# A change to a kernel

A Trainium2 kernel in raw Bass. Each change is traced through the code before it is run; then its result is given, and at the end why.

## The inputs

From the reference program:

~~~python
D_MODEL = 1024
BATCH = 1
SEQ = 512
DEPTH = 2
HEAD_DIM = 64
ATTN_HEADS = 8
ATTN_KV_HEADS = 2
ATTN_GROUP = ATTN_HEADS // ATTN_KV_HEADS
WINDOW = 128
ATTN_BLOCK = 128
ROPE_THETA = 10000.0
RET_HEADS = 4
RET_DK = 64
RET_DV = 64
RET_CHUNK = 128
GLA_HEADS = 4
GLA_DK = 32
GLA_DV = 64
GLA_CHUNK = 64
GLA_GATE_RANK = 16
GLA_GATE_NORMALIZER = 16.0
EPS = 1e-6
ATTN_W = ATTN_HEADS * HEAD_DIM
RET_W = RET_HEADS * RET_DV
GLA_W = GLA_HEADS * GLA_DV
D_MIX = ATTN_W + RET_W + GLA_W
IN_SIZES = (
    ATTN_HEADS * HEAD_DIM, ATTN_KV_HEADS * HEAD_DIM, ATTN_KV_HEADS * HEAD_DIM, ATTN_W,
    RET_HEADS * RET_DK, RET_HEADS * RET_DK, RET_HEADS * RET_DV, RET_W,
    GLA_HEADS * GLA_DK, GLA_HEADS * GLA_DK, GLA_HEADS * GLA_DV, GLA_W,
    GLA_GATE_RANK,
)
D_IN = sum(IN_SIZES)
IN_SPLITS = [int(s) for s in np.cumsum(IN_SIZES)[:-1]]
Q_BLOCK = 128
LN_EPS = 1e-5
RMS_EPS = 1e-5
N_BUCKETS = 32
MAX_DISTANCE = 2048
N_BIAS_COLS = 16
A_HEADS = 4
A_QK = 64
A_V = 128
D_V = 64
def setup_inputs(seed=0):
    out = dict(first_inputs(seed))
    for name, value in second_inputs(seed + 1).items():
        if name != "x":
            out[name + "_2"] = value
    return out
def setup_inputs(seed=0):
    import zlib
    import numpy as np
    out = dict(_drawn_inputs(seed))
    spreads = {}
    factors = {'pre_norm_gain': 3.238,
     'post_norm_gain': 5.763,
     'attn_sinks': 8.0,
     'gla_gate_b': 8.0,
     'gla_norm_gain': 7.901,
     'ev_lambda_2': 3.077,
     'ev_subln_2': 8.0,
     'od_cmp_pe_2': 7.821,
     'od_q_norm_2': 8.0,
     'od_kv_norm_2': 8.0,
     'ffn_conv_b_2': 8.0}
    for name, (base, spread) in spreads.items():
        noise = np.random.default_rng([zlib.crc32(name.encode()), seed]).standard_normal(out[name].shape)
        drawn = base * np.exp(spread * noise) if base else spread * noise
        out[name] = jnp.asarray(drawn.astype(out[name].dtype))
    for name, factor in factors.items():
        out[name] = (out[name] * factor).astype(out[name].dtype)
    return out
~~~

## The kernel

This version passes the check below. Parts that the changes do not touch are left out, as marked.

~~~python
from contextlib import ExitStack
import numpy as np
import concourse.bass as bass
from concourse import mybir
F32 = mybir.dt.float32
F32R = mybir.dt.float32r
I32 = mybir.dt.int32
ACT = mybir.ActivationFunctionType
ALU = mybir.AluOpType
AX = mybir.AxisListType
P = 128
T = 512
# ... lines 13 to 15 left out
KD = D // P
# ... lines 17 to 24 left out
TILE = T * 4
HSPAN = 896
BUCKETS = 32
WIDEST = 1280
NTILES = 34
# ... lines 30 to 37 left out
VEC_LEN = int(VEC_AT[-1])
# ... lines 39 to 79 left out
class Side:
    def __init__(self):
        self.given, self.taken, self.last = {}, {}, None
        self.job = self.seg = self.turn = self.group = self.sq = self.step = 0
        self.emptied = {"act": 0, "dve": 0}
        self.first = self.depth = self.base = 0
    def signals(self, sem):
        self.given[id(sem)] = self.given.get(id(sem), 0) + 1
        self.last = (sem, self.given[id(sem)])
        return sem
    def after(self, sem, n=1):
        self.taken[id(sem)] = self.taken.get(id(sem), 0) + n
        return self.taken[id(sem)]
    def emptied_by(self, by):
        self.emptied[by] += 1
        self.job += 1
    def begins(self, depth, base=0):
        self.first, self.depth, self.base = self.job, depth, base
    def bank(self):
        return self.base + (self.job - 1 - self.first) % self.depth
def build(nc, io, cst, out, stop=None):
    ctx = ExitStack()
    with ctx:
        ends = {"end": -(-nc.sbuf_base // 32) * 32}
# ... lines 104 to 106 left out
        def split(name, tiles, offset):
            return nc.alloc_sbuf_tensor_at(name, [P, tiles, T], F32R, offset=offset)
        X = sb("X", [KD, T])
        H = sb("H", [KD, T])
        Z = sb("Z", [NTILES, T])
        BIAS = sb("BIAS", [8 * HSPAN])
        RING = sb("RING", [2 * SLOTS, 8, P])
        S = sb("S", [2, WIDEST])
        E = sb("E", [2, WIDEST])
        ends["end"] += 64
# ... lines 117 to 122 stand in the diff
        WLO = [nc.alloc_sbuf_tensor_at(f"WLO{i}", [P, 8, P], F32R, offset=ends["RING"] + (SLOTS + 2 * i + 1) * 2 * TILE)
               for i in range(2)]
        MROPE = sb("MROPE", [2, T])
        MATS = sb("MATS", [8, P])
        SMALL = sb("SMALL", [1000])
        VECTORS = [[(0, 8, io["c"].rearrange("o (k p) -> (o k) p", p=P)),
# ... lines 129 to 140 left out
        VEC = sb("VEC", [366])
        TINY = sb("TINY", [160])
        RS = sb("RS", [T])[:, :]
        PS = ctx.enter_context(nc.psum_tensor("PS", [P, 8, T], F32))
        SCR = nc.dram_tensor("bias_vectors", [16, VEC_LEN], F32, kind="Internal").ap()
        IDN, STACK, ROT32, ONES_D, ONES_64, ONES_128, ONES_384, ONES_256 = (MATS[:, i, :] for i in range(8))
        EPS6, EPS5, ONE = TINY[:, 0:1], TINY[:, 1:2], TINY[:, 2:3]
# ... lines 148 to 159 left out
        QG, KVG, SUBG = VEC[:, 120:123], VEC[:, 123:125], VEC[:, 125:126]
# ... lines 161 to 181 left out
        CAUSAL = SMALL[:, 0:512]
        KCT = SMALL[:, 512:574]
# ... lines 184 to 191 stand in the diff
        SQM2 = STAT[:, 2:5:2, :]
        MEAN_PS, MSQ_PS = PS[:, 4, :], PS[:, 5, :]
        RT = S[:, 1, 512:1024]
        NORM_SQ, NORM_RS = Z[:, 20:25, :], Z[:, 25:27, :]
        HALVES = [STAT[:, i, :] for i in range(4)]
# ... lines 197 to 207 left out
        HOT_CUTS = [(c, min(T, VEC_LEN - c)) for c in range(0, VEC_LEN, T)]
# ... lines 209 to 215 left out
        WSPLIT = ends["RING"] + SLOTS * 2 * TILE
# ... lines 217 to 223 left out
        ET_SLOTS = [spare(f"ETW{i}", WSPLIT + i * TILE, [4, P])[:, :, :] for i in range(8)] \
# ... lines 225 to 228 left out
        pe_step, act_step, dve_step = sem("pe_step"), sem("act_step"), sem("dve_step")
# ... lines 230 to 239 left out
        w_hi, w_split, w_used, hi_ready, lo_ready = (sem(n) for n in ("w_hi", "w_split", "w_used", "hi_ready", "lo_ready"))
        acc_ready, acc_free_act, acc_free_dve = sem("acc_ready"), sem("acc_free_act"), sem("acc_free_dve")
        at_scores, at_free, at_max, at_exp, at_probs, at_turned, at_turn_free, at_values, at_mixed = (
            sem(f"at_{n}") for n in ("scores", "free", "max", "exp", "probs", "turned", "turn_free", "values", "mixed"))
        sq_ready, sq_used, rstd_ready, normed = sem("sq_ready"), sem("sq_used"), sem("rstd_ready"), sem("normed")
# ... lines 245 to 256 left out
        def at(part, d0):
            return (d0,) + part[1:]
        def job(kind, chunks, src, dst, how="copy", by="act", m=P, **more):
            return dict(kind=kind, chunks=chunks, src=src, dst=dst, how=how, by=by, m=m, **more)
        def feat(w, c0, src, dst, m=P, nk=KD, **more):
            chunks = [[cols(w, c0, m, k0, min(8, nk - k0))] for k0 in range(0, nk, 8)]
            return job("F", chunks, src, dst, m=m, **more)
# ... lines 264 to 276 left out
        def turned_jobs(jobs):
            return followed(jobs, lambda j: dict(kind="V", chunks=[], of=j, by="act", how=j.get("late", "turned"),
                                                 to=j.get("to", j["dst"])))
        def turned_halves(jobs, cos, sin):
            return followed([dict(j, how="halves") for j in jobs],
                            lambda j: dict(kind="N", chunks=[], of=j, cos=cos, sin=sin, by="dve", how="turn"))
        def with_rope(jobs, rot, cos, sin):
# ... lines 284 to 289 stand in the diff
            if s in ("proj", "out", "odd_out"):
                return [H[:, k, :] for k in range(KD)]
            if s == "even_out":
                return [H[:, k, :] for k in range(6)]
            if s in ("even_in", "odd_in", "up", "store"):
                return [X[:, k, :] for k in range(KD)]
            return [z(CQ + k) for k in range(5)] if s == "odd_up" else []
# ... lines 297 to 310 left out
        def first_jobs(l):
# ... lines 312 to 321 left out
            jobs += [feat(w, 768 + 128 * i, src, z(AG + i), how="silu") for i in range(4)]
            jobs += [feat(w, 2048 + 128 * i, src, z(RG + i), how="silu") for i in range(2)]
            jobs += [feat(w, 2816 + 128 * i, src, z(GG + i), how="silu") for i in range(2)]
            return jobs
# ... lines 326 to 332 stand in the diff
            jobs = [feat(w, 128 * i, src, z(QA + i)) for i in range(4)]
            jobs += [feat(w, 512 + 128 * i, src, z(KA + i)) for i in range(4)]
            jobs += turned_jobs([feat(w, 1024 + 128 * i, src, z(VA + i)) for i in range(4)])
            for br in range(3):
                jobs += [feat(w, 1536 + 768 * br + 128 * i, src, z(BQ + 2 * br + i)) for i in range(2)]
# ... lines 338 to 341 left out
        def odd_jobs():
# ... lines 343 to 353 left out
            turned = dict(kind="R", chunks=[], of=stacked, rot=ROT32, cos=MROPE[:, 0, :], sin=MROPE[:, 1, :], by="dve")
            cq = [feat(w, 1304 + 128 * i, src, z(CQ + i), square=i) for i in range(3)]
            ckv = [feat(w, 1688 + 128 * i, src, z(CKV + i), square=3 + i) for i in range(2)]
            windows, normed = (dict(kind="N", chunks=[], of=j, by="dve", how=how) for j, how in ((cv, "windows"), (ckv[1], "norms")))
            sums = [dict(kind="Q", chunks=[], by="act", how="rstd", first=a, n=n, ones=ones)
# ... lines 359 to 406 left out
        def unit(groups, turns, values, dst, scale, joint=False, diff=False, gates=None, late=False):
            c, side, at = 0, any(g["side"] for g in groups), 0
# ... lines 409 to 421 left out
        def group(q, k, n, bias, side=False):
# ... lines 423 to 443 left out
        def even_units():
            got = []
            for h0 in (0, 2):
                for b in UNIT_BLOCKS:
                    n = (b + 1) * B
                    bias = back(BFULL4[:, h0:h0 + 2, :], b * B + 127, n)
                    groups = [group([[half(QA + 2 * m + h0 // 2, h, b * B, B)] for h in range(2)],
                                    [[half(KA + 2 * m + h0 // 2, h, 0, n)] for h in range(2)], n, bias) for m in range(2)]
                    turns = fours([(a, kb * B, B) for kb in range(b + 1) for a in range(2)])
                    values = [(a, ztok(VA + h0 + a, kb, 0, P)) for kb in range(b + 1) for a in range(2)]
                    got.append(unit(groups, turns, values, H[:, h0:h0 + 2, b * B:b * B + B], 64 ** -0.5, diff=True))
            for t in range(2):
                for b in UNIT_BLOCKS:
                    groups, turns, values, c = [], [], [], 0
# ... lines 458 to 470 left out
        def odd_units():
            got = []
            for t in range(4):
                g = t // 2
                for b in UNIT_BLOCKS:
# ... lines 476 to 480 left out
                    bias = back(BFULL8[:, 2 * t:2 * t + 2, :], B * b + 511, n)
                    groups += [group(q, [[Z[r, kt + (g + a) % 2, 0:n]] for a, r in enumerate(rows)], n, bias) for kt in (SK, WK)]
                    values = [(a, VC[:, g, :]) for a in range(2)]
                    turns = []
# ... lines 485 to 492 left out
            for t in range(4):
                for b in UNIT_BLOCKS:
                    n = (b + 1) * B
                    r0 = [32 * ((2 * t + a) % 4) for a in range(2)]
                    q = [[half(QN + t, a, b * B, B), Z[r0[a]:r0[a] + 32, QR + t // 2, b * B:b * B + B]] for a in range(2)]
                    k = [[half(KN + t, a, 0, n), Z[r0[a]:r0[a] + 32, KR, 0:n]] for a in range(2)]
                    bias = back(CAUSAL, b * B + 127, n).unsqueeze(1).broadcast_to([P, 2, n])
                    turns = fours([(a, kb * B, B) for kb in range(b + 1) for a in range(2)])
# ... lines 501 to 508 stand in the diff
            for u in UNITS["even_mix"] + UNITS["odd_mix"]:
                u["n"], n_unit = n_unit, n_unit + 1
# ... lines 511 to 516 left out
                    seen.append(n_free)
                n_max += u["side"] + 1 if not u["joint"] else 1
                n_exp += len(u["softmaxes"])
                n_prob += len(u["softmaxes"]) if not u["diff"] else 4
                n_value += 2
# ... lines 522 to 533 stand in the diff
        else:
            stages += [("store", 0)]
        def jobs_of(s, l):
            plans = {"mix": lambda: mod_steps(l), "proj": lambda: first_jobs(l),
                     "out": lambda: out_jobs(io["w_out"][l], 8, "copy"), "even_in": even_jobs,
                     "even_out": lambda: out_jobs(io["ev_w_out_2"][0], 6, "res"),
                     "odd_in": odd_jobs, "odd_up": mla_jobs,
                     "odd_out": lambda: out_jobs(io["od_w_out_2"][0], 8, "res"),
                     "up": lambda: up_jobs(l), "down": lambda: down_jobs(l)}
# ... lines 543 to 555 stand in the diff
            return sum(KD - 2 for t, _ in stages[:stages.index((s, l))] if t in TAILS + ("mod",))
        def reused(base, k):
            return base + max(1, k - 2)
# ... lines 559 to 585 left out
        def _(pool):
# ... lines 587 to 610 left out
        def _(sp):
# ... lines 612 to 652 left out
        def _(pe):
            me = Side()
            mm = nc.tensor.matmul
# ... lines 656 to 665 left out
            def done(ins):
# ... lines 667 to 673 left out
            def products(bank, i2, i, k, last, src):
                hi, lo = src(k)
# ... lines 676 to 678 left out
            def first_two(jobs, n, lag, at_step, also):
                banks, at = [begin(j["by"]) for j in jobs], at_split[0]
# ... lines 681 to 713 left out
            def linear(jobs, n_inputs, tail=None, meet=None, lag=LAG, at_step=None, also=None):
# ... lines 715 to 718 left out
                for j in jobs:
# ... lines 720 to 741 left out
                    elif j["kind"] == "F":
                        k, total = 0, sum(parts[0][2] for parts in j["chunks"])
                        for parts in j["chunks"]:
                            nk, i2 = parts[0][2], at_split[0] % 2
# ... lines 746 to 763 left out
                    elif j["kind"] == "G":
                        w, nk = slot(j["chunks"][0])
# ... lines 766 to 772 left out
                    elif j["kind"] == "C":
                        if j["kv"] == 0 and j["h"] == 0:
                            pe.wait_ge(cmp_ready, me.after(cmp_ready))
                        for a, parts in enumerate(j["chunks"]):
                            w, nk = slot(parts)
# ... lines 778 to 780 left out
                    elif j["kv"] == 0:
                        w, nk = slot(j["chunks"][0])
                        for i in range(2):
                            ins = mm(bank[:, 0:62], w[:, i, :], H1[:, i, :], start=(i == 0), stop=(i == 1))
                    else:
                        w, nk = slot(j["chunks"][0])
# ... lines 787 to 796 left out
            def attention(units):
# ... lines 798 to 806 left out
                def turn(u, i):
                    if i == 0:
                        pe.wait_ge(at_probs, u["probs"])
                    at = u["turn"] + i
                    if at:
                        pe.wait_ge(at_turn_free, at)
                    buf = SE[u["n"] % 4]
                    for x, (a, c, w) in enumerate(u["turns"][i]):
                        c += a * u["width"]
                        ins = nc.tensor.transpose(PS[0:w, 6, x * B:x * B + B], buf[:, c:c + w], IDN)
                    ins.then_inc(at_turned, 1)
                def values(u):
                    pe.wait_ge(at_turn_free, u["turned"])
                    if u["n"]:
                        pe.wait_ge(at_mixed, u["n"])
                    blocks = [(ET_SLOTS[(u["turn"] + i) % 10][0:w, x, :]) for i, four in enumerate(u["turns"])
                              for x, (a, c, w) in enumerate(four)]
                    last = len(blocks) - 2
                    for a in range(2) if u["diff"] else [None]:
                        for i, ((b, v), probs) in enumerate(zip(u["values"], blocks)):
                            if a is not None and b != a:
                                continue
                            out = PS[:, 7, b * B:b * B + B] if u["diff"] else PS[64 * b:64 * b + 64, 7, 0:B]
# ... lines 830 to 835 stand in the diff
                    groups = units[i + 1]["groups"] if i + 1 < n else []
                    for x in range(max(len(turns), len(groups))):
                        if x < len(turns):
                            turn(units[i - 3], x)
                        if x < len(groups):
# ... lines 841 to 846 stand in the diff
                    u = todo[i]
                    if n0 + i:
                        pe.wait_ge(swa_free, n0 + i)
                    for a in range(2):
                        mm(PS[:, a, 0:u["n"]], u["q"][a], u["k"][a], start=True, stop=True).then_inc(swa_scores, 1)
                def turn(i):
# ... lines 853 to 1029 left out
            def gla_head_sums(squares, l):
                pe.wait_ge(mod_added, group_count(l, len(GROUPS[l]) - 1))
                for i in range(2):
                    pe.wait_ge(sq_ready, squares + i + 1)
                    mm(PS[:, 6 + i, :], ONES_64, GLA_SQ[:, i, :], start=True, stop=True).then_inc(gla_sums, 1)
            def mixers(l):
# ... lines 1036 to 1038 left out
                for _ in range(MIX_SLOTS):
                    next(window)
                    next(state)
# ... lines 1042 to 1048 stand in the diff
                if s == "mod":
                    pe.wait_ge(first_in, C_IN)
                    bank = begin("act")
                    done(nc.tensor.transpose(bank[:, 0:56], VROWS[0:56, 0:P], IDN[0:56, 0:56]))
# ... lines 1053 to 1124 left out
        def _(act):
# ... lines 1126 to 1129 left out
            def take():
                me.emptied_by("act")
                act.wait_ge(acc_ready, me.job)
                return PS[:, me.bank(), :]
            def square(dst, src, k, used):
                if k >= 2:
                    act.wait_ge(*used)
                fn(dst, src, ACT.Square).then_inc(me.signals(sq_ready), 1)
            def rstd(dst, src, eps):
                fn(dst, src, ACT.Ln, bias=eps).then_inc(me.signals(act_step), 1)
                act.wait_ge(*me.last)
                fn(dst, dst, ACT.Exp, scale=-0.5).then_inc(me.signals(rstd_ready), 1)
            def shifted(tiles, bias, split=True):
                for k, t in enumerate(tiles):
                    act.wait_ge(normed, me.after(normed))
                    fn(HI[:, k, :] if split else t, t, ACT.Identity, bias=bias(k), scale=1.0).then_inc(me.signals(hi_ready), 1)
# ... lines 1146 to 1156 stand in the diff
                                            ap=[[1, P], [VEC_LEN, view.shape[1]], [1, view.shape[2]]])) \
                    .then_inc(bias_in, 16)
            n_bias, n_hi, at_split, chunks = [0], [0], [0], split_chunks()
            def weights(upto):
                while n_hi[0] < min(upto, len(chunks)):
                    raw, landed, _, _ = chunks[n_hi[0]]
# ... lines 1163 to 1165 left out
                    fn(WHI[n_hi[0] % 2][:, 0:raw.shape[1], :], raw, ACT.Copy).then_inc(w_hi, 1)
# ... lines 1167 to 1172 left out
            def linear(jobs, l, tail=None, late=None, hold=False, early=False):
                n, upto = 0, at_split[0] + sum(len(j["chunks"]) for j in jobs if j["kind"] == "F") if hold else len(chunks)
                weights(at_split[0] + 1)
                for i, j in enumerate(jobs):
# ... lines 1177 to 1210 left out
                    elif how == "halves":
                        if n_halves[0] >= 4:
                            act.wait_ge(halves_used, n_halves[0] - 3)
                        to = HALVES[n_halves[0] % 4]
# ... lines 1215 to 1252 left out
                    elif how == "vc":
                        fn(VC, bank[0:31, 0:128].rearrange("p (g d) -> p g d", g=2), ACT.Copy) \
                            .then_inc(me.signals(acc_free_act), 1)
                    elif how == "conv":
                        fn(GPAD[:, n % 2, 2:T + 2], bank, ACT.Copy).then_inc(me.signals(acc_free_act), 1)
                        n += 1
                weights(min(at_split[0] + 2, upto))
                if tail is not None and jobs[0]["how"] == "res":
                    act.wait_ge(mean_kept, me.after(mean_kept))
                    fn(MEAN2, MEAN, ACT.Square).then_inc(me.signals(mean_sq), 1)
# ... lines 1263 to 1268 left out
            def attention(units):
                def exp(u, i):
                    if i == 0:
                        act.wait_ge(at_max, u["maxima"])
                    a, c, w, at = u["softmaxes"][i]
                    c += a * u["width"]
                    x = SE[u["n"] % 4][:, c:c + w]
                    fn(x, x, ACT.Exp, bias=UNIT_MAX[u["n"] % 2][:, at:at + 1], scale=1.0,
                        accum_out=UNIT_DEN[u["n"] % 3][:, at:at + 1]).then_inc(at_exp, 1)
                def collect(u, i):
                    four, at = u["turns"][i], u["turn"] + i
                    w = four[0][2]
                    act.wait_ge(at_turned, at + 1)
                    if at >= 10:
                        act.wait_ge(at_values, OWNER[at - 10]["done"])
                    fn(ET_SLOTS[at % 10][0:w, 0:len(four), :],
                        PS[0:w, 6, 0:len(four) * B].rearrange("p (x q) -> p x q", x=len(four)), ACT.Copy) \
                        .then_inc(at_turn_free, 1)
                def mixed(u):
# ... lines 1288 to 1297 stand in the diff
                        if x < len(exps):
# ... lines 1299 to 1304 stand in the diff
                def exps(i):
                    n = todo[i]["n"] + 1
                    act.wait_ge(swa_max, n0 + i + 1)
                    for a in range(2):
                        at = 2 * (i % 3) + a
                        fn(pair_e(i % 3, a, n), PAIR_S[:, i % 3, a, 0:n], ACT.Exp, bias=NMAX[:, at:at + 1], scale=1.0,
                            accum_out=DEN[:, at:at + 1]).then_inc(me.signals(swa_exp), 1)
# ... lines 1312 to 1316 left out
                def mixed(i):
                    t, b = todo[i]["t"], todo[i]["b"]
                    act.wait_ge(swa_values, 2 * (n0 + i + 1))
                    fn(H[:, t, b * B:b * B + B], PS[:, 5, 0:B], ACT.Copy).then_inc(me.signals(swa_mixed), 1)
                def normalise(i):
                    n, r = todo[i]["n"], i % 3
                    act.wait_ge(swa_recip, n0 + i + 1)
                    for a in range(2):
                        e = pair_e(r, a, n)
                        fn(e, e, ACT.Copy, scale=RDEN[:, 2 * r + a:2 * r + a + 1]).then_inc(me.signals(swa_probs), 1)
# ... lines 1327 to 1418 left out
            def ret_squares():
                for t in range(2):
                    act.wait_ge(*me.last)
                    fn(RET_SQ[:, t, :], H[:, 4 + t, :], ACT.Square).then_inc(me.signals(sq_ready), 1)
            def ret_rstd():
                for t in range(2):
                    fn(RET_RS[:, t, :], take(), ACT.Ln, bias=EPS6).then_inc(me.signals(acc_free_act), 1)
                act.wait_ge(*me.last)
                fn(RET_RS, RET_RS, ACT.Exp, scale=-0.5).then_inc(me.signals(rstd_ready), 1)
            def gla_rstd(l):
                act.wait_ge(*me.last)
                act.preload_act_table(ACT.Ln)
                for t in range(2):
                    fn(GLA_SQ[:, t, :], H[:, 6 + t, :], ACT.Square).then_inc(me.signals(sq_ready), 1)
                act.wait_ge(gla_sums, 2 * (l + 1))
# ... lines 1434 to 1459 stand in the diff
                    hankel(BFULL8, 0, 0, 0)
                if s == "mod":
                    for c0, n, src in VECTORS[0]:
# ... lines 1463 to 1472 left out
                    fn(VEC[:, 0:56], bank[:, 0:56], ACT.Copy).then_inc(me.signals(acc_free_act), 1)
# ... lines 1474 to 1500 left out
                if s == "prenorm":
                    for k in range(KD):
                        act.wait_ge(normed, me.after(normed))
# ... lines 1504 to 1512 left out
                elif s == "store":
                    shifted(inputs_of(s), lambda k: LNB[:, 3, k:k + 1], False)
                    for k in range(KD):
                        me.emptied_by("act")
                        act.wait_ge(acc_ready, me.job)
                        fn(XIN[:, :, k * P:k * P + P], PS[:, k % 4, :].rearrange("p (b f) -> p b f", b=NB), ACT.Copy) \
                            .then_inc(me.signals(row_ready), 1)
                elif s != "mod":
                    if s == "proj":
# ... lines 1522 to 1527 stand in the diff
                           (HEADS_OF[s, l], n_lows) if (s, l) in HEADS_OF else None, s in HOLDS, s in HOLDS + ("odd_in",))
                    n_lows += len(inputs_of(s))
                if s == "even_in":
                    act.wait_ge(side_dve, me.after(side_dve))
                    act.wait_ge(*me.last)
                    fn(LTMP[:, 2:4], LTMP[:, 0:2], ACT.Exp).then_inc(me.signals(side_act), 1)
# ... lines 1534 to 1539 left out
        def _(dve):
            me = Side()
            tt, ts, stt = nc.vector.tensor_tensor, nc.vector.tensor_scalar, nc.vector.scalar_tensor_tensor
            def take():
                me.emptied_by("dve")
                dve.wait_ge(acc_ready, me.job)
                return PS[:, me.bank(), :]
# ... lines 1547 to 1572 left out
            def turned_by_halves(j):
                d, to = j["of"]["dst"], HALVES[n_halves[0] % 4]
# ... lines 1575 to 1577 left out
                tt(to, to, j["sin"], ALU.mult).then_inc(me.signals(dve_step), 1)
                tt(d, d, j["cos"], ALU.mult).then_inc(me.signals(dve_step), 1)
                dve.wait_ge(*me.last)
                if "swapped" in j["of"]:
                    for a in range(2):
                        r, o = slice(64 * a, 64 * a + 64), slice(64 - 64 * a, 128 - 64 * a)
                        tt(j["of"]["swapped"][o, :], d[r, :], to[r, :], ALU.add).then_inc(me.signals(dve_step), 1)
                    dve.wait_ge(*me.last)
                tt(d, d, to, ALU.add).then_inc(me.signals(halves_used), 1)
            n_halves = [0]
            def squared(n, squares):
                dve.wait_ge(sq_ready, squares + n)
# ... lines 1590 to 1594 left out
                    dve.sem_inc(sum_ready, 1)
            def rstd_known():
                dve.wait_ge(rstd_ready, me.after(rstd_ready))
# ... lines 1598 to 1607 stand in the diff
                for k in range(KD + 1):
                    if k < KD:
                        if k >= N_CENTRED:
                            centred(k)
                        dve.wait_ge(*me.last)
                        stt(X[:, k, :], X[:, k, :], LNG[:, n, k:k + 1], RS, ALU.mult, ALU.mult) \
                            .then_inc(me.signals(normed), 1)
# ... lines 1615 to 1617 left out
            def weights(upto):
                while n_lo[0] < min(upto, len(chunks)):
                    raw, i2 = chunks[n_lo[0]][0], n_lo[0] % 2
                    nk = raw.shape[1]
                    n_lo[0] += 1
                    dve.wait_ge(w_hi, n_lo[0])
                    tt(WLO[i2][:, 0:nk, :], raw, WHI[i2][:, 0:nk, :], ALU.subtract).then_inc(me.signals(w_split), 1)
# ... lines 1625 to 1673 left out
            def attention(units):
# ... lines 1675 to 1701 left out
                def normalise(u):
# ... lines 1703 to 1716 left out
                    if u["diff"]:
# ... lines 1718 to 1722 left out
                        for a in range(2):
                            e0, e1 = (buf[:, a * u["width"] + m * w:a * u["width"] + m * w + w] for m in range(2))
                            stt(e0, e0, rden[:, 2 * a:2 * a + 1], e1, ALU.mult, ALU.add).then_inc(me.signals(at_probs), 1)
                        return
# ... lines 1727 to 1738 stand in the diff
                def scaled(i):
                    u, r = todo[i], i % 3
# ... lines 1741 to 1760 left out
            def state_lane(l):
# ... lines 1762 to 1915 left out
                for t in range(2):
# ... lines 1917 to 1919 left out
                    tt(H[:, 6 + t, :], H[:, 6 + t, :], z(GG + t), ALU.mult).then_inc(me.signals(normed), 1)
# ... lines 1921 to 1923 left out
            def mixers(l):
                window, state = swa_lane(l), state_lane(l)
                next(state)
                for _ in range(MIX_SLOTS):
                    next(window)
                    next(state)
# ... lines 1930 to 1942 stand in the diff
                nc.vector.tensor_copy(z(29), z(22).bitcast(I32)).then_inc(me.signals(dve_step), 1)
                for n in range(2):
                    r, c, turns = z(23 + 3 * n), z(24 + 3 * n), z(25 + 3 * n)
# ... lines 1946 to 1948 left out
                    ts(turns, r, float(1 / (2 * np.pi)), whole, ALU.mult, ALU.add).then_inc(me.signals(dve_step), 1)
                    dve.wait_ge(*me.last)
                    ts(turns, turns, whole, None, ALU.subtract).then_inc(me.signals(dve_step), 1)
                    for part in parts:
                        dve.wait_ge(*me.last)
                        stt(r, turns, -part, r, ALU.mult, ALU.add).then_inc(me.signals(dve_step), 1)
                    dve.wait_ge(*me.last)
                    ts(r, r, 3.1415925, -3.1415925, ALU.min, ALU.max).then_inc(me.signals(dve_step), 1)
                    dve.wait_ge(*me.last)
                    stt(c, r, -1.0, r, ALU.mult, ALU.min) \
                        .then_inc(me.signals(dve_step), 1)
# ... lines 1960 to 1966 stand in the diff
                    nc.vector.memset(SEL, 0.0).then_inc(me.signals(dve_step), 1)
                    dve.wait_ge(*me.last)
# ... lines 1969 to 1972 left out
                    nc.vector.memset(EPS5, 1e-5).then_inc(me.signals(dve_step), 1)
# ... lines 1974 to 1976 left out
                    for k in range(KD):
                        bank = take()
                        nc.vector.tensor_copy(X[:, k, :], bank).then_inc(me.signals(acc_free_dve), 1)
                        if k >= 2:
                            dve.wait_ge(sq_ready, k)
# ... lines 1982 to 2029 left out
                else:
# ... lines 2031 to 2035 left out
                    if s == "proj":
                        nc.vector.memset(z(GAT), 1.0).then_inc(me.signals(gates_open), 1)
                        for k in range(KD + 1):
                            if k < KD:
                                dve.wait_ge(*me.last)
                                stt(H[:, k, :], X[:, k, :], GA[:, k:k + 1], RS, ALU.mult, ALU.mult) \
                                    .then_inc(me.signals(normed), 1)
# ... lines 2043 to 2046 left out
                    elif s == "even_in":
                        dve.wait_ge(*me.last)
                        tt(GB, MOD[1][:, 16:24], POSTG[:, 1, :], ALU.mult).then_inc(me.signals(dve_step), 1)
                        for k in range(KD + 1):
                            if k < KD:
                                dve.wait_ge(*me.last)
                                stt(z(k), z(k), GB[:, k:k + 1], RS, ALU.mult, ALU.mult).then_inc(me.signals(dve_step), 1)
                                dve.wait_ge(*me.last)
                                tt(X[:, k, :], X[:, k, :], z(k), ALU.add).then_inc(me.signals(normed), 1)
                            if k:
# ... lines 2057 to 2062 stand in the diff
                    linear(jobs_of(s, l), l, squares_before(s, l) if s in TAILS else None, s in HOLDS)
                    if s not in TAILS + HOLDS:
                        weights(at_split[0] + 2)
# ... lines 2066 to 2069 left out
                    elif s in TAILS:
# ... lines 2071 to 2077 left out
                        tt(RS, MSQ_PS, MEAN2, ALU.subtract).then_inc(me.signals(var_ready), 1)
# ... lines 2079 to 2105 left out
def kernel(**inputs):
# ... lines 2107 to 2110 left out
    for name in _INS:
        a = np.ascontiguousarray(inputs[name])
        arrays["in_" + name] = a
        io[name] = nc.dram_tensor("in_" + name, a.shape, mybir.dt.from_np(a.dtype), kind="ExternalInput").ap()
# ... lines 2115 to 2121 left out
~~~

## The check

Each version is built for the chip and then run in the instruction-level simulator with its race detector on. The run must end, and the outputs must be finite and agree with the reference within bounds. A version can fail by a data race, a semaphore race, a deadlock, NaN or inf, wrong values, a read of memory that it has not written, or a refusal by the build. The simulator fills memory that was never written with NaN and refuses most reads of bytes that still belong to an earlier tile.

## Change 1, to the kernel above

~~~diff
--- before.py
+++ after.py
@@ -117,6 +117,7 @@
         ET = sb("ET", [2, WIDEST // B, B])
         HI = split("HI", 8, ends["E"] + 2 * TILE)
         LO = split("LO", 8, ends["H"])
+        HI_MIXED = split("HI_MIXED", 8, ends["Z"])
         HIDDEN = split("HIDDEN", 2 * NF, ends["Z"])
         WHI = [nc.alloc_sbuf_tensor_at(f"WHI{i}", [P, 8, P], F32R, offset=ends["RING"] + (SLOTS + 2 * i) * 2 * TILE)
                for i in range(2)]
@@ -184,8 +185,7 @@
         VC = SMALL[0:31, 576:704].rearrange("p (g d) -> p g d", g=2)
         H1 = SMALL[:, 704:828].rearrange("p (h c) -> p h c", h=2)
         GATES = SMALL[:, 860:956]
-        SQ4 = S.rearrange("p a t -> p (a t)")[:, 0:2048].rearrange("p (a t) -> p a t", a=4)
-        RS4 = ET.rearrange("p a b q -> p (a b q)")[:, 0:2048].rearrange("p (a t) -> p a t", a=4)
+        SQ4, RS4 = Z[:, 8:12, :], Z[:, 30:34, :]
         STAT = S.rearrange("p a t -> p (a t)").rearrange("p (a t) -> p a t", a=5)
         SQS, XSUM, SQSUM, MEAN2 = STAT[:, 0:2, :], STAT[:, 2, :], STAT[:, 3, :], STAT[:, 4, :]
         MEAN = STAT[:, 3, :]
@@ -284,6 +284,8 @@
             return followed(jobs, lambda j: dict(kind="R", chunks=[], of=j, rot=rot, cos=cos, sin=sin, by="dve"))
         def src(k):
             return HI[:, k, :], LO[:, k, :]
+        def mixed_src(k):
+            return HI_MIXED[:, k, :], LO[:, k, :]
         def hidden(k):
             return HIDDEN[:, k, :], HIDDEN[:, NF + k, :]
         def inputs_of(s):
@@ -326,7 +328,7 @@
         def out_jobs(w, nk, how):
             if how == "copy":
                 return [feat(w, 128 * n, src, z(n), nk=nk, n=n) for n in range(KD)]
-            return [feat(w, 128 * n, src, X[:, n, :], nk=nk, how="res", by="dve", n=n) for n in range(KD)]
+            return [feat(w, 128 * n, mixed_src, X[:, n, :], nk=nk, how="res", by="dve", n=n) for n in range(KD)]
         QA, KA, VA, BQ, BK, BV = 0, 4, 8, 12, 18, 24
         def even_jobs():
             w = io["ev_w_in_2"][0]
@@ -501,8 +503,15 @@
                     values = [(a, ztok(MV + t, kb, 64 * a, 64)) for kb in range(b + 1) for a in range(2)]
                     got.append(unit([group(q, k, n, bias)], turns, values, H[:, 4 + t, b * B:b * B + B], 96 ** -0.5))
             return got
+        SUMS_AT = 11
+        LOWS_AT = {True: {17: (0, 1, 2, 3, 4)},
+                   False: {22: (0,), 23: (1,), 24: (2,), 25: (3,), 28: (4,), 32: (5,), 33: (6,)}}
+        HIGHS_AT = {True: {18: (0, 1), 19: (2, 3), 20: (4,)},
+                    False: {21: (0,), 22: (1,), 23: (2,), 24: (3,), 26: (4,), 30: (5,), 34: (6,)}}
         UNITS = {"even_mix": even_units(), "odd_mix": odd_units()}
-        OWNER = []
+        OWNER, TURN_BANK = [], []
+        def turns_collected(at):
+            return max((n + 1 for n in range(at) if TURN_BANK[n] == TURN_BANK[at]), default=0)
         def count_units():
             n_unit = n_score = n_free = n_max = n_exp = n_prob = n_value = 0
             mains, sides = [], []
@@ -522,12 +531,16 @@
                 u["maxima"], u["exps"], u["probs"], u["done"] = n_max, n_exp, n_prob, n_value
                 u["turn"] = len(OWNER)
                 OWNER.extend([u] * len(u["turns"]))
+                TURN_BANK.extend([6] * len(u["turns"]))
                 u["turned"] = len(OWNER)
+                if u["n"] == SUMS_AT:
+                    OWNER.extend([u] * 4)
+                    TURN_BANK.extend([6] * 4)
         count_units()
         stages = [("mod", 0)]
         for l in range(LAYERS):
             stages += [(s, l) for s in ("prenorm", "proj", "mix", "out")][0 if l else 1:]
-        stages += [("even_in", 0), ("even_mix", 0), ("even_sub", 0), ("even_out", 0), ("up", 0), ("down", 0),
+        stages += [("even_in", 0), ("even_mix", 0), ("even_out", 0), ("up", 0), ("down", 0),
                    ("odd_in", 0), ("odd_up", 0), ("odd_mix", 0), ("odd_out", 0), ("up", 1), ("down", 1)]
         if stop:
             stages = stages[:stages.index(stop) + 1]
@@ -543,13 +556,13 @@
             return plans[s]() if s in plans else []
         N_HI = sum(len(inputs_of(s)) for s, _ in stages if s != "store")
         LINEAR = ("proj", "out", "even_in", "even_out", "up", "down", "odd_in", "odd_up", "odd_out")
-        BANKS = {"mod": len(VECTORS) + KD + len(HOT_CUTS), "mix": 4, "even_sub": 4}
+        BANKS = {"mod": len(VECTORS) + KD + len(HOT_CUTS), "mix": 4}
         HEADS_OF = {("up", 0): 0, ("odd_in", 0): 1, ("up", 1): 2, ("store", 0): 3}
         TAILS = ("out", "even_out", "down", "odd_out")
         HOLDS = ("proj", "even_in", "odd_up")
         N_CENTRED, LAG = 4, 3
         def squares_before(s, l):
-            n = {"mod": KD, "mix": 4, "even_sub": 4, "odd_in": 5}
+            n = {"mod": KD, "mix": 4, "even_mix": 4, "odd_in": 5}
             return sum(KD if t in TAILS or (t, m) == ("prenorm", 1) else n.get(t, 0)
                        for t, m in stages[:stages.index((s, l))])
         def used_before(s, l):
@@ -830,6 +843,12 @@
                             ins = mm(out, v, probs, start=(i < 2), stop=(i >= last))
                             if i >= last:
                                 ins.then_inc(at_values, 1)
+                def sums(u):
+                    for k in range(4):
+                        at = u["turned"] + k
+                        pe.wait_ge(at_turn_free, turns_collected(at))
+                        pe.wait_ge(sq_ready, n_sq + k + 1)
+                        mm(PS[:, TURN_BANK[at], :], ONES_128, SQ4[:, k, :], start=True, stop=True).then_inc(at_turned, 1)
                 n = len(units)
                 for i in range(-1, n + 4):
                     turns = range(len(units[i - 3]["turns"])) if 0 <= i - 3 < n else []
@@ -841,6 +860,8 @@
                             scores(units[i + 1], groups[x])
                     if 0 <= i - 4 < n:
                         values(units[i - 4])
+                    if 0 <= i - 3 < n and units[i - 3]["n"] == SUMS_AT:
+                        sums(units[i - 3])
             def swa_lane(l):
                 todo, n0 = swa_pairs(), 16 * l
                 def scores(i):
@@ -1042,7 +1063,7 @@
                 for _ in state:
                     pass
             for n_met, (s, l) in enumerate(stages, 1):
-                me.begins(*((1, 7) if s == "mix" else (2, 6) if s == "mod" else (4 if s in LINEAR or s == "even_sub" else 2,)))
+                me.begins(*((1, 7) if s == "mix" else (2, 6) if s == "mod" else (4 if s in LINEAR else 2,)))
                 n_sq = squares_before(s, l)
                 if s == "mix" and l == 0:
                     pe.wait_ge(const_in, N_CONST[0])
@@ -1146,11 +1167,11 @@
             def shifted_late(k, n, lows):
                 act.wait_ge(lo_ready, lows + k + 1)
                 fn(X[:, k, :], X[:, k, :], ACT.Identity, bias=LNB[:, n, k:k + 1], scale=1.0).then_inc(me.signals(x_shifted), 1)
-            def inputs(tiles, added=False, first=0):
+            def inputs(tiles, added=False, first=0, to=HI):
                 for k, t in enumerate(tiles, first):
                     if added:
                         act.wait_ge(normed, me.after(normed))
-                    fn(HI[:, k, :], t, ACT.Copy).then_inc(me.signals(hi_ready), 1)
+                    fn(to[:, k, :], t, ACT.Copy).then_inc(me.signals(hi_ready), 1)
             def hankel(view, vec, c0, start):
                 n_bias[0] += 1
                 act.dma_start(view, bass.AP(tensor=SCR.tensor, offset=c0 * VEC_LEN + int(VEC_AT[vec]) + start,
@@ -1288,10 +1309,26 @@
                     act.wait_ge(at_values, u["done"])
                     out = PS[:, 7, 0:2 * B].rearrange("p (a q) -> p a q", a=2) if u["diff"] else PS[:, 7, 0:B]
                     fn(u["dst"], out, ACT.Copy).then_inc(me.signals(at_mixed), 1)
-                n = len(units)
+                def squares():
+                    act.wait_ge(*me.last)
+                    for k in range(4):
+                        fn(SQ4[:, k, :], H[:, k, :], ACT.Square).then_inc(me.signals(sq_ready), 1)
+                def head_rstd(u):
+                    for k in range(4):
+                        at = u["turned"] + k
+                        act.wait_ge(at_turned, at + 1)
+                        fn(RS4[:, k, :], PS[:, TURN_BANK[at], :], ACT.Ln, bias=EPS5).then_inc(me.signals(at_turn_free), 1)
+                    act.wait_ge(*me.last)
+                    fn(RS4, RS4, ACT.Exp, scale=-0.5).then_inc(me.signals(rstd_ready), 1)
+                def high(k):
+                    act.wait_ge(*me.last)
+                    inputs([H[:, k, :]], even and k < 4, k, HI_MIXED)
+                n, even = len(units), units is UNITS["even_mix"]
                 for i in range(n + 5):
                     if 0 <= i - 5 < n:
                         mixed(units[i - 5])
+                    if even and i == 13:
+                        squares()
                     exps = range(len(units[i - 1]["softmaxes"])) if 0 <= i - 1 < n else []
                     turns = range(len(units[i - 3]["turns"])) if 0 <= i - 3 < n else []
                     for x in range(max(len(exps), len(turns))):
@@ -1299,6 +1336,10 @@
                             exp(units[i - 1], x)
                         if x < len(turns):
                             collect(units[i - 3], x)
+                    if even and i - 3 == SUMS_AT:
+                        head_rstd(units[i - 3])
+                    for k in HIGHS_AT[even].get(i, ()):
+                        high(k)
                 weights(at_split[0] + 2)
             def swa_lane(l):
                 todo, n0 = swa_pairs(), 16 * l
@@ -1434,26 +1475,15 @@
                 fn(GLA_RS, PS[:, 6:8, :], ACT.Ln, bias=EPS6).then_inc(me.signals(act_step), 1)
                 act.wait_ge(*me.last)
                 fn(GLA_RS, GLA_RS, ACT.Exp, scale=-0.5).then_inc(me.signals(rstd_ready), 1)
-            def head_squares(tiles, eps):
-                for i, t in enumerate(tiles):
-                    if i < 2:
-                        act.wait_ge(*me.last)
-                    fn(SQ4[:, i, :], t, ACT.Square).then_inc(me.signals(sq_ready), 1)
-                act.preload_act_table(ACT.Ln)
-                for i in range(len(tiles)):
-                    fn(RS4[:, i, :], take(), ACT.Ln, bias=eps).then_inc(me.signals(acc_free_act), 1)
-                act.wait_ge(*me.last)
-                both = RS4[:, 0:len(tiles), :]
-                fn(both, both, ACT.Exp, scale=-0.5).then_inc(me.signals(rstd_ready), 1)
             n_lows = 0
             for n_met, (s, l) in enumerate(stages, 1):
-                me.begins(*((1, 7) if s == "mix" else (2, 6) if s == "mod" else (4 if s in LINEAR or s == "even_sub" else 2,)))
+                me.begins(*((1, 7) if s == "mix" else (2, 6) if s == "mod" else (4 if s in LINEAR else 2,)))
                 if s == "even_in":
                     hankel(BFULL4, 0, 0, 511 - 127)
                     hankel(BWIN, 1, 4, 0)
                     hankel(BD4, 2, 8, 0)
                     hankel(BD16, 3, 12, 0)
-                if s == "even_sub":
+                if s == "even_out":
                     act.dma_start(MROPE[:, :, :], cst["mla_rope"]).then_inc(bias_in, 16)
                     act.dma_start(CAUSAL, cst["causal"]).then_inc(bias_in, 16)
                 if s == "odd_up":
@@ -1522,6 +1552,8 @@
                         shifted(inputs_of(s), lambda k: MOD[l][:, k:k + 1])
                     elif (s, l) in HEADS_OF:
                         shifted(inputs_of(s), lambda k: LNB[:, HEADS_OF[s, l], k:k + 1])
+                    elif s in ("even_out", "odd_out"):
+                        inputs(inputs_of(s)[-1:], False, len(inputs_of(s)) - 1, HI_MIXED)
                     elif s != "out":
                         inputs(inputs_of(s), s == "even_in")
                     linear(jobs_of(s, l), l, used_before(s, l) if s in TAILS else None,
@@ -1598,10 +1630,10 @@
             def centred(k):
                 dve.wait_ge(*me.last)
                 tt(X[:, k, :], X[:, k, :], MEAN, ALU.subtract).then_inc(me.signals(dve_step), 1)
-            def low(k, t, bias):
+            def low(k, t, bias, hi=HI):
                 dve.wait_ge(hi_ready, me.after(hi_ready))
                 if bias is None:
-                    tt(LO[:, k, :], t, HI[:, k, :], ALU.subtract).then_inc(me.signals(lo_ready), 1)
+                    tt(LO[:, k, :], t, hi[:, k, :], ALU.subtract).then_inc(me.signals(lo_ready), 1)
                 else:
                     stt(LO[:, k, :], t, bias, HI[:, k, :], ALU.add, ALU.subtract).then_inc(me.signals(lo_ready), 1)
             def normalised(n):
@@ -1727,12 +1759,21 @@
                     for a, c, w, at in u["softmaxes"]:
                         c += a * u["width"]
                         ts(buf[:, c:c + w], buf[:, c:c + w], rden[:, at:at + 1], None, ALU.mult).then_inc(me.signals(at_probs), 1)
-                n, every = len(units), UNITS["even_mix"] + UNITS["odd_mix"]
+                def head_scaled():
+                    rstd_known()
+                    dve.wait_ge(*me.last)
+                    for k in range(4):
+                        stt(H[:, k, :], H[:, k, :], SUBG, RS4[:, k, :], ALU.mult, ALU.mult).then_inc(me.signals(normed), 1)
+                n, every, even = len(units), UNITS["even_mix"] + UNITS["odd_mix"], units is UNITS["even_mix"]
                 for i in range(n + 2):
                     if i < n:
                         scaled(units[i])
                     if i >= 2:
                         normalise(units[i - 2])
+                    if even and i == 16:
+                        head_scaled()
+                    for k in LOWS_AT[even].get(i, ()):
+                        low(k, H[:, k, :], None, HI_MIXED)
                 weights(at_split[0] + 2)
             def swa_lane(l):
                 todo, n0 = swa_pairs(), 16 * l
@@ -1930,13 +1971,6 @@
                     next(window)
                 for _ in state:
                     pass
-            def head_scaled(tiles, gain):
-                for _ in tiles:
-                    me.emptied_by("act")
-                rstd_known()
-                dve.wait_ge(*me.last)
-                for n, t in enumerate(tiles):
-                    stt(t, t, gain, RS4[:, n, :], ALU.mult, ALU.mult).then_inc(me.signals(dve_step), 1)
             def angles():
                 whole, parts = 12582912.0, (6.28125, 0.0019350051879882812, 3.01991605e-7)
                 dve.wait_ge(*me.last)
@@ -1960,7 +1994,7 @@
                     dve.wait_ge(*me.last)
                     ts(c, c, float(np.pi / 2), None, ALU.add).then_inc(me.signals(side_dve if n else dve_step), 1)
             for n_met, (s, l) in enumerate(stages, 1):
-                me.begins(*((1, 7) if s == "mix" else (2, 6) if s == "mod" else (4 if s in LINEAR or s == "even_sub" else 2,)))
+                me.begins(*((1, 7) if s == "mix" else (2, 6) if s == "mod" else (4 if s in LINEAR else 2,)))
                 if s == "mod":
                     me.emptied_by("act")
                     nc.vector.memset(ONE, 1.0).then_inc(me.signals(dve_step), 1)
@@ -2057,6 +2091,8 @@
                                 low(k - 1, X[:, k - 1, :], None)
                     elif (s, l) in HEADS_OF:
                         normalised(HEADS_OF[s, l])
+                    elif s in ("even_out", "odd_out"):
+                        low(len(inputs_of(s)) - 1, inputs_of(s)[-1], None, HI_MIXED)
                     elif s != "out":
                         for k, t in enumerate(inputs_of(s)):
                             low(k, t, None)
~~~

### Trace

1. The hunks in diff order.
- HI_MIXED: a new F32R view, 8 tiles, at the offset of Z.
- SQ4 and RS4 move from S and ET to Z[8:12] and Z[30:34].
- `mixed_src`; the "res" out jobs use it.
- SUMS_AT = 11, LOWS_AT, HIGHS_AT, TURN_BANK, `turns_collected`. OWNER gains 4 entries after unit 11. Stage even_sub is dropped.
- squares_before: the 4 squares move to even_mix; BANKS loses its even_sub entry.
- PE: `sums` into bank 6, with waits on at_turn_free and sq_ready and increments of at_turned. `begins` is edited on three engines.
- ACT: `inputs(to=)`, `squares`, `head_rstd`, `high`; the MROPE and CAUSAL loads move to even_out; the last input of even_out and odd_out is copied there.
- DVE: `low(hi=)`, `head_scaled`, and lows inside the mix.

2. HI_MIXED. WHI sits at `ends["RING"] + (SLOTS + 2 * i) * 2 * TILE`, inside a ring of 2*SLOTS slots, so `ends[name]` is a start offset. HI_MIXED therefore covers Z[0:8], and LO covers H tile for tile. Does any even unit still read Z[0:8] when `high` writes it? Z[0:8] is QA and KA, used by units 0 to 7. The first high is at i = 18, after `mixed(units[13])`, whose wait on at_values implies the earlier scores are finished. This closes for even. In odd, the first high is at i = 21, after mixed(16). Units 0 to 15 are complete by then. Where the later odd units keep their operands is left out in part (the values of QN, KN, MV), so nothing is claimed there.

3. SQ4 = Z[8:12] = VA. VA is read by `values` of units 0 to 7. `squares()` runs at i = 13 after mixed(units[8]), which waits `at_values >= done` of unit 8, and matmuls complete in order. H[:, 0:4] was finished by mixed(7) at i = 12. `act.wait_ge(*me.last)` in `squares` follows `me.signals(at_mixed)`, and mixed is the issuer of at_mixed that the printed lines show, so that target is a true count. Closed. RS4 = Z[30:34]: the even tiles named run to BV + 5 = 29, so no printed even operand lies there.

4. PE `sums`, at i = 14, after turn(11), scores(15) and values(10). With every TURN_BANK entry 6, `turns_collected(at)` equals at. With T = turned of unit 11, k = 0 waits at_turn_free >= T, and k = 3 waits T+3. The bank is therefore drained before each matmul overwrites it. The output is 512 fp32, one bank, with start and stop set. ACT waits at_turned >= T+k+1. These counts agree.

5. Does the OWNER gap deadlock `collect`? Slots T to T+3 are skipped, so collect(12, x) has at = T+4+x and waits for the owner of T+x-6. If that owner is unit 11, it needs values(11), which PE issues after all turns of unit 12. A hang therefore needs a non-final x of unit 12 to reach back into unit 11 or the gap. The turn lists of these units are left out. A width up to 1280 for each of two maps means at most 20 blocks, or 5 turns. With turn counts estimated as 2, 3, 4, 5 for the four blocks, an ascending order gives n11 = 5 and n12 = 2. Then x = 0 looks at T-6, which belongs to unit 10, and x = 1 looks at T-5, which belongs to unit 11. That is the last turn, so PE goes on to values(11) and releases it. Descending order gives n11 = 2, n12 = 5, and x = 4 looks at T-2, again the last turn. No hang is shown; the order of UNIT_BLOCKS is not printed.

6. ACT `head_rstd`, at i = 14. It has four trips:
`fn(RS4[:, k, :], PS[...], ACT.Ln, bias=EPS5).then_inc(me.signals(at_turn_free), 1)`, then
`act.wait_ge(*me.last)`, then
`fn(RS4, RS4, ACT.Exp, scale=-0.5)`.
Does the wait really cover the fourth Ln? `signals` counts in `given` only the increments registered through it: `self.given[id(sem)] = self.given.get(id(sem), 0) + 1`. The other increment of at_turn_free on ACT, in `collect`, is plain: `.then_inc(at_turn_free, 1)` with no `me.signals`. So before the loop `given[at_turn_free]` is 0, and after four trips `me.last` is (at_turn_free, 4). The semaphore itself stands at T before the first Ln, and T is far above 4: eleven earlier units have at least one turn each, plus those of unit 11. The wait is met at once, even with no Ln finished. The target that would cover the fourth Ln is T+4.

7. Could another wait order the four Ln writes before the Exp? The matmul for k = 3 waits at_turn_free >= T+3, so Ln 0, 1 and 2 have completed before at_turned reaches T+4, and Ln 3 waits on that. Tiles 30 to 32 are ordered this way. For Z[33], the fourth Ln, nothing stands between it and the Exp except issue order on ACT. The Exp reads Z[33] and writes it in place.

8. Is issue order enough on ScalarE? The Trainium skill, "ScalarE/VectorE/GpSimdE queues are strict FIFO" in its PSUM page, speaks of queue order. Its VectorE page reports that a same-engine read-after-write without a semaphore can be stale, and names a ScalarE accumulator output used as the next operand. The kernel's own `rstd` puts `signals(act_step)` and a wait between Ln and Exp, and `ret_rstd` registers acc_free_act before its wait. There the `given` count holds every increment of the semaphore. Here the intended wait exists but carries the wrong number. This is an unordered write and read of Z[33] on every schedule.

9. DVE `head_scaled` at i = 16 waits rstd_ready, issued by the Exp. `high(0..3)` waits normed, one increment for each tile. `low` waits hi_ready and writes LO over the same H tile it reads, after ACT has copied it. Even: DVE i = 17 runs normalise(15) before its lows, so ACT can reach i = 18 to 20. Odd: low(6) at i = 33 follows normalise(31), so ACT can reach i = 34. Low(0) at 22 needs ACT i = 21, whose collect(18) needs probabilities made at DVE i = 20. No cycle appears.

10. Other counts. Even has 6 inputs: 0 to 4 in the mix, 5 in even_out. Odd has 8: 0 to 6 in the mix, 7 in odd_out. hi_ready and lo_ready totals are unchanged. H[:, 4] in even is complete after mixed(11) at i = 16 and copied at i = 20. In odd, H[:, 4..6] complete at i = 24, 28 and 32 and are copied at 26, 30 and 34. The squares count of 4 moves to even_mix and precedes even_out in the stage list. The removed `head_squares` and `head_scaled` take their four bank jobs with them on all three engines, matching the removed BANKS entry.

11. Weighing. The certain fault is the vacuous wait in `head_rstd`: at_turn_free >= 4 where T+4 is needed, leaving the fourth Ln and the in-place Exp on RS4 unordered. The value may even come out right in a timed run, but a race detector sees the missing edge. The possible hang in step 5 depends on an unprinted order and closes for the natural ones. The forecast is a data race on Z[33].

Verdict before the run: it fails with a data race (chance of passing: 9 in 100).

### Result

The version failed with a data race.

~~~text
RaceCondition: Single-core race (core 0)
READ(Z_51) without proper synchronization with prior op WRITE(Z_51) which is Activation instruction #750, but this READ is only synchronized with Activation instructions through #749.
Prior Instruction I-12241 : ACT Activation wait:S[at_turned]>=30 out=[dt.float32@Z_51_set+16896:[[17408, 128], [1, 512]]] in=[dt.float32@PS_set+3072:[[4096, 128], [1, 512]], dt.float32@TINY_69_set+1:[[160, 128], [1, 1]], 1, 0] func=ActivationFunctionType.Ln  update:S[at_turn_free]++1
Current Instruction I-12243 : ACT Activation wait:S[at_turn_free]>=4 out=[dt.float32@Z_51_set+15360:[[17408, 128], [1, 2048]]] in=[dt.float32@Z_51_set+15360:[[17408, 128], [1, 2048]], 0, -0.5, 0] func=ActivationFunctionType.Exp  update:S[rstd_ready]++1
~~~

## Trying a fix

Step 6 found this: the Exp's `wait:S[at_turn_free]>=4` is the vacuous target, and the fourth Ln, #750, waits at_turned>=30, so T is 26. The repair must wait for T+4 = 30. `signals` cannot count `collect`'s plain increments, so the target comes from `u["turned"]`.

~~~diff
--- before.py
+++ after.py
@@ -1318,6 +1318,6 @@
                         at = u["turned"] + k
                         act.wait_ge(at_turned, at + 1)
-                        fn(RS4[:, k, :], PS[:, TURN_BANK[at], :], ACT.Ln, bias=EPS5).then_inc(me.signals(at_turn_free), 1)
-                    act.wait_ge(*me.last)
+                        fn(RS4[:, k, :], PS[:, TURN_BANK[at], :], ACT.Ln, bias=EPS5).then_inc(at_turn_free, 1)
+                    act.wait_ge(at_turn_free, u["turned"] + 4)
                     fn(RS4, RS4, ACT.Exp, scale=-0.5).then_inc(me.signals(rstd_ready), 1)
                 def high(k):
~~~

The wait for 30 is met only when all four Ln writes have finished, and no later increment is needed to reach it, so it cannot hang. The plain increment leaves the semaphore's total alone, and the Exp still registers rstd_ready as the last signal. The main risk is a second fault that the first hid: the odd units' operands under HI_MIXED and the slot order after the gap rest on left-out lines. Chance of passing: 77 in 100.

The patched version deadlocked.

~~~text
DeadlockException: Deadlock detected!
simulate(): machine quiescent with 24 timeline(s) still parked — deadlock:
  core 0 I-12260: parked on SemWait { wait: SyncWait { sync_type: semaphore, id: 158, ant_name: Some("at_values"), wait_mode: sem_ge_imm, wait_value: Some(24), wait_reg: None }, receive_overhead_ns: 8 }
  core 0 I-12262: parked on DeviceAcquire { device: Engine { engine: Activation, component: WAIT_STAGE }, role: OTHER, parts: DeviceParts { mask: 65535, mode: 0 } }
  core 0 I-15430: parked on SemWait { wait: SyncWait { sync_type: semaphore, id: 154, ant_name: Some("at_exp"), wait_mode: sem_ge_imm, wait_value: Some(48), wait_reg: None }, receive_overhead_ns: 7 }
  core 0 I-15432: parked on DeviceAcquire { device: Engine { engine: DVE, component: WAIT_STAGE }, role: OTHER, parts: DeviceParts { mask: 65535, mode: 0 } }
[cut]
~~~

### A second try, on top of the first

The first fault is gone: ACT issues the Exp, I-12243, and stops later at I-12260. A deadlock that the race hid now shows. ACT waits for at_values>=24, and 24 is `done` of unit 11 at two per unit. In `collect` it comes from `OWNER[at - 10]`. Unit 12 starts at T+4 = 30, so x = 3 looks up entry 23. This is likely unit 11's first, with three turns in unit 11 and five in unit 12; UNIT_BLOCKS is left out and the message is cut. PE issues `values` of unit 11 only after unit 12's last turn, which needs this `collect`. The line at fault is `OWNER.extend([u] * 4)`: the sums use bank 6 but no ET slot. A repair can number slots apart from bank turns, restoring the ten-slot reach in both `collect` and `values`.

~~~diff
--- before.py
+++ after.py
@@ -530,10 +530,9 @@
                 n_value += 2
                 u["maxima"], u["exps"], u["probs"], u["done"] = n_max, n_exp, n_prob, n_value
-                u["turn"] = len(OWNER)
+                u["turn"], u["slot"] = len(TURN_BANK), len(OWNER)
                 OWNER.extend([u] * len(u["turns"]))
                 TURN_BANK.extend([6] * len(u["turns"]))
-                u["turned"] = len(OWNER)
+                u["turned"] = len(TURN_BANK)
                 if u["n"] == SUMS_AT:
-                    OWNER.extend([u] * 4)
                     TURN_BANK.extend([6] * 4)
         count_units()
@@ -833,5 +832,5 @@
                     if u["n"]:
                         pe.wait_ge(at_mixed, u["n"])
-                    blocks = [(ET_SLOTS[(u["turn"] + i) % 10][0:w, x, :]) for i, four in enumerate(u["turns"])
+                    blocks = [(ET_SLOTS[(u["slot"] + i) % 10][0:w, x, :]) for i, four in enumerate(u["turns"])
                               for x, (a, c, w) in enumerate(four)]
                     last = len(blocks) - 2
@@ -1298,10 +1297,10 @@
                         accum_out=UNIT_DEN[u["n"] % 3][:, at:at + 1]).then_inc(at_exp, 1)
                 def collect(u, i):
-                    four, at = u["turns"][i], u["turn"] + i
+                    four, at, slot = u["turns"][i], u["turn"] + i, u["slot"] + i
                     w = four[0][2]
                     act.wait_ge(at_turned, at + 1)
-                    if at >= 10:
-                        act.wait_ge(at_values, OWNER[at - 10]["done"])
-                    fn(ET_SLOTS[at % 10][0:w, 0:len(four), :],
+                    if slot >= 10:
+                        act.wait_ge(at_values, OWNER[slot - 10]["done"])
+                    fn(ET_SLOTS[slot % 10][0:w, 0:len(four), :],
                         PS[0:w, 6, 0:len(four) * B].rearrange("p (x q) -> p x q", x=len(four)), ACT.Copy) \
                         .then_inc(at_turn_free, 1)
~~~

Unit 12 now starts at slot 26, so its fourth collect looks back to entry 19, before unit 11, while at_turned and at_turn_free still count the four sums. Writer and reader of an ET slot use the same number, and ten slots separate reuses as before the change. The risk is a left-out user of OWNER, or a race over HI_MIXED against later odd operands that no run has reached yet. Chance of passing: 76 in 100.

The patched version passed the check.

The passing run shows that the race and the deadlock are gone; the patched version was not run on a chip. The patch cures both: the Exp waits for all four Ln writes, and slot reuse waits only for the unit that filled the slot ten slots earlier. It gives up no part of the change. Unit 11's three turns and unit 12's five are a guess at left-out lines, and no run tested a hunk of the second try alone.

## Why change 1 failed

Two rules decide this case. From the code: where one engine's compute instructions raise a semaphore by 1 each, as ACT raises at_turn_free here, a wait on that semaphore that is to cover one of these increments must name at least the total that the semaphore has after it, and `signals` knows only the increments that pass through it, while `collect` raises at_turn_free plainly. Before the change `head_squares` signalled acc_free_act, whose printed increments on ACT all pass through `signals`.

Also from the code: where an index chooses a buffer and also finds the wait for its reuse, a number that fills no buffer shortens the reach of that wait, which is safe only if the wait still names work that can finish without the waiter. OWNER numbered both the turns through bank 6 and the ET slots. The four sums take turns but no slot, so a `collect` at one of the ten numbers after the gap looked up to four filled slots less far back and could wait for `values` that PE issues only after it. Before the change each turn filled one slot, so one number served for both.

Chip harm from the first fault is unclear. The VectorE page of the Trainium skill reports stale same-engine reads on VectorE, and on ScalarE for an accumulator output used as the next `scale`. Z[33] is also the last quarter of the Exp's read.

The trace in hindsight. The forecast of a data race on Z[33] was right. Step 6 decided it, with the right lines and the wait of 4 against T+4, and step 7 gave the right reason why the other three Lns are covered.

Step 5 asked the right question about the OWNER gap and named the condition for a hang: a non-final turn of unit 12 that reaches back into unit 11. It then tried only an ascending and a descending order, and the first patched version deadlocked. Its estimated turn counts of 2, 3, 4, 5 fit the messages: likely 12 turns for units 0 to 7 and 14 for units 8 to 11, with an order that is neither of the two. Step 11 set the hang aside because it closed for those orders.

Step 10's "on all three engines" rests on left-out PE lines: the diff shows bank jobs removed on ACT and DVE. Step 2 leaves part of the odd operands open; the passing run of the patched version shows no fault there.

To carry over. When a new wait takes its target from a helper's own count, check that the helper counts every earlier increment of that semaphore, or compute the target from a count that does. When new work joins a shared numbering, check each thing that the number indexes, because a gap brings the waits on buffer reuse closer.
